# A change to a kernel

A Trainium2 kernel in Tile. Each change is traced through the code before it is run; then its result is given, and at the end why.

## The inputs

From the reference program:

~~~python
D_MODEL = 1024
BATCH = 1
SEQ = 512
DEPTH = 2
DA_HEADS = 4
DA_QK_DIM = 64
DA_V_DIM = 2 * DA_QK_DIM
DA_ROT_DIM = DA_QK_DIM // 4
ROPE_THETA = 500000.0
Q_BLOCK = 128
RET_HEADS = 4
RET_QK_DIM = 32
RET_V_DIM = 2 * RET_QK_DIM
RET_THETA = 10000.0
RET_CHUNK = 128
POOL_GROUPS = 4
POOL_DIM = 64
POOL_WINDOWS = (2, 4, 8, 16)
DA_WIDTH = DA_HEADS * DA_V_DIM
RET_WIDTH = RET_HEADS * RET_V_DIM
POOL_WIDTH = POOL_GROUPS * POOL_DIM
MIX_WIDTH = DA_WIDTH + RET_WIDTH + POOL_WIDTH
SPLIT_SIZES = (DA_HEADS * 2 * DA_QK_DIM, DA_HEADS * 2 * DA_QK_DIM, DA_WIDTH,
               RET_HEADS * RET_QK_DIM, RET_HEADS * RET_QK_DIM, RET_WIDTH, RET_WIDTH,
               POOL_WIDTH)
IN_WIDTH = 2560
D_FF = 2816
CONV_WIDTH = 3
EPS = 1e-6
kernel_name = "hymba_style_diffattn_retention_pool_hybrid"
_drawn_inputs = setup_inputs
def setup_inputs(seed: int = 0) -> dict:
    key = jax.random.key(seed)
    ks = jax.random.split(key, 24)
    f32 = jnp.float32
    def nrm(k, shape, scale):
        return jax.random.normal(k, shape, f32) * scale
    def gain(k, shape):
        return 1.0 + 0.05 * jax.random.normal(k, shape, f32)
    L = DEPTH
    return {
        "x": nrm(ks[0], (BATCH, SEQ, D_MODEL), 1.0),
        "norm_mix_pre": gain(ks[1], (L, D_MODEL)),
        "norm_mix_post": gain(ks[2], (L, D_MODEL)),
        "w_in": nrm(ks[3], (L, D_MODEL, IN_WIDTH), D_MODEL ** -0.5),
        "lambda_q1": nrm(ks[4], (L, DA_QK_DIM), 0.1),
        "lambda_k1": nrm(ks[5], (L, DA_QK_DIM), 0.1),
        "lambda_q2": nrm(ks[6], (L, DA_QK_DIM), 0.1),
        "lambda_k2": nrm(ks[7], (L, DA_QK_DIM), 0.1),
        "diff_subln": gain(ks[8], (L, DA_V_DIM)),
        "ret_norm": gain(ks[9], (L, RET_WIDTH)),
        "pool_w": nrm(ks[10], (L, POOL_GROUPS, POOL_DIM, POOL_DIM), POOL_DIM ** -0.5),
        "pool_scale": 0.5 + 0.1 * jax.random.normal(ks[11], (L, POOL_WIDTH), f32),
        "w_out": nrm(ks[12], (L, MIX_WIDTH, D_MODEL), MIX_WIDTH ** -0.5),
        "norm_mlp_pre": gain(ks[13], (L, D_MODEL)),
        "norm_mlp_post": gain(ks[14], (L, D_MODEL)),
        "w_up": nrm(ks[15], (L, D_MODEL, 2 * D_FF), D_MODEL ** -0.5),
        "conv_w": nrm(ks[16], (L, CONV_WIDTH, 2 * D_FF), CONV_WIDTH ** -0.5),
        "conv_b": nrm(ks[17], (L, 2 * D_FF), 0.02),
        "w_down": nrm(ks[18], (L, D_FF, D_MODEL), D_FF ** -0.5),
    }
def setup_inputs(seed=0):
    import zlib
    import numpy as np
    out = dict(_drawn_inputs(seed))
    spreads = {}
    factors = {}
    for name, (base, spread) in spreads.items():
        noise = np.random.default_rng([zlib.crc32(name.encode()), seed]).standard_normal(out[name].shape)
        drawn = base * np.exp(spread * noise) if base else spread * noise
        out[name] = __import__('jax').numpy.asarray(drawn.astype(out[name].dtype))
    for name, factor in factors.items():
        out[name] = (out[name] * factor).astype(out[name].dtype)
    return out
~~~

## The kernel

This version passes the check below. Parts that the changes do not touch are left out, as marked.

~~~python
# ... lines 1 to 6 stand in the diff
from concourse import mybir
from concourse._compat import with_exitstack
F32 = mybir.dt.float32
F32R = mybir.dt.float32r
I32 = mybir.dt.int32
AF = mybir.ActivationFunctionType
# ... lines 13 to 18 stand in the diff
DEPTH = 2
NT = S // P
KC = D // P
# ... lines 22 to 28 left out
NW = 6
NRAW = 3
_CONST_PARTS = [
    ("ident", 128), ("mask", 128), ("decay", 512), ("xi", 128), ("zeta", 4), ("bm", 4),
# ... lines 33 to 40 left out
_PAR_PARTS = [("conv", 44 * 4), ("gmix", 8), ("gmlp", 8), ("subln", 1), ("retn", 2), ("pools", 2), ("pw", 256)]
_PAR_AT = {}
# ... lines 43 to 47 left out
def _constants():
# ... lines 49 to 65 left out
    pos = np.arange(S, dtype=np.float32)
    for name, rot, theta in (("a", 16, 500000.0), ("r", 32, 10000.0)):
# ... lines 68 to 70 left out
        for f, fn in (("cos", np.cos), ("sin", np.sin)):
            t = fn(ang).reshape(NT, P, half).transpose(1, 0, 2)
# ... lines 73 to 80 left out
def tile_trunk(ctx: ExitStack, tc: tile.TileContext, x, win, wout, wup, wdown, gpost, par, lam, const, out):
    nc = tc.nc
    te, ve, se, ge, sy = nc.tensor, nc.vector, nc.scalar, nc.gpsimd, nc.sync
    one = ctx.enter_context(tc.tile_pool(name="one", bufs=1))
    wp = ctx.enter_context(tc.tile_pool(name="wp", bufs=NW))
    rp = ctx.enter_context(tc.tile_pool(name="rp", bufs=NRAW))
    t4p = ctx.enter_context(tc.tile_pool(name="t4p", bufs=2))
# ... lines 88 to 94 stand in the diff
        return f"{s}_{uid[0]}"
    TAGS = {"m": ["m"] * 4, "x": ["s", "s", "b", "o"]}
    BUFS = {"m": 4, "s": 2, "b": 1, "o": 1}
    def bank(tag, shape=(P, 512)):
        return pp.tile(list(shape), F32, tag=tag, name=nm("ps_" + tag), bufs=BUFS[tag])
    ROLES = {"any": list(range(8)), "p0": [0, 1, 2], "p1": [3, 4], "aT": [5, 6], "on": [7]}
    turn = {r: 0 for r in ROLES}
    def t2(role="any", w=512):
        ring = ROLES[role]
        k = ring[turn[role] % len(ring)]
        turn[role] += 1
        return t2p.tile([P, w], F32, tag=f"t2_{k}", name=nm("t2"), padded_shape=[P, 512])
    def t4():
        return t4p.tile([P, D], F32, tag="t4", name=nm("t4"))
    def small(w):
        return sp.tile([P, w], F32, tag="sm", name=nm("sm"), padded_shape=[P, 16])
    def rot_tmp(w):
        return sp.tile([P, w], F32, tag="rt", name=nm("rt"), bufs=2, padded_shape=[P, 256])
    cst = one.tile([P, NCONST], F32, tag="cst", name="cst")
    def C(name):
        lo, hi = _CONST_AT[name]
        return cst[:, lo:hi]
    ident = C("ident")
    xs = one.tile([P, NT, D], F32, tag="xs", name="xs")
    hth = one.tile([P, KC, S], F32R, tag="hth", name="hth")
    htl = one.tile([P, KC, S], F32R, tag="htl", name="htl")
    units = []
    for l in range(DEPTH):
        for s in range(5):
            for j in range(4):
                units.append((win[l, s, j], ("in", l, j)))
        for k in range(KC):
            units.append((wout[l, k], ("out", l, k)))
# ... lines 128 to 134 left out
    state = {"dma": 0, "split": 0, "free": NW, "space": None}
    params = {}
    def load_params(l):
        t = one.tile([P, NPAR], F32, tag="par", name=nm("par"))
        se.dma_start(t, par[l])
        pr = {k: t[:, lo:hi] for k, (lo, hi) in _PAR_AT.items()}
# ... lines 141 to 149 left out
        ve.tensor_tensor(out=lp.rearrange("p (a d) -> p a d", a=2), in0=lv[:, :, 0, :], in1=lv[:, :, 1, :], op=ALU.mult)
# ... lines 151 to 155 left out
        ve.tensor_tensor(out=nl, in0=le[:, 1:2], in1=le[:, 0:1], op=ALU.subtract)
# ... lines 157 to 159 left out
    def emit_dma():
# ... lines 161 to 164 left out
        r = rp.tile([P, D], F32, tag="raw", name=nm("raw"))
        sy.dma_start(r, units[j][0])
        raws[j] = r
    def emit_split():
        j = state["split"]
# ... lines 170 to 172 left out
        if kind == "out" and i >= KC - 3:
            if state["space"] is None:
                return False
            n = 2 * (i - KC + 3)
            h, lo = state["space"][:, n, :], state["space"][:, n + 1, :]
        else:
            if state["free"] == 0:
                return False
            state["free"] -= 1
            h = wp.tile([P, D], F32R, tag="wh", name=nm("wh"))
            lo = wp.tile([P, D], F32R, tag="wl", name=nm("wl"))
        state["split"] += 1
        r = raws.pop(j)
        if kind == "down":
            se.copy(h, r)
            ve.tensor_tensor(out=lo, in0=r, in1=h.bitcast(F32), op=ALU.subtract)
        else:
            pr = params[l]
            if kind == "out":
                cuts = [(0, D, pr["ws"][:, i:i + 1])]
            else:
                g = pr["gmix" if kind == "in" else "gmlp"]
                cuts = [(c * 512, c * 512 + 512, g[:, 2 * i + c:2 * i + c + 1]) for c in range(2)]
            for a, b, sc in cuts:
                se.activation(h[:, a:b], r[:, a:b], AF.Copy, scale=sc)
# ... lines 198 to 249 stand in the diff
        del halves[j]
        kind, l, i = units[j][1]
        if kind != "out" or i < KC - 3:
            pending.append(2)
    def tick():
        for i in range(len(pending)):
            pending[i] -= 1
        while pending and pending[0] <= 0:
# ... lines 258 to 272 stand in the diff
        ve.tensor_scalar(v, ss, inv_n, EPS, op0=ALU.mult, op1=ALU.add)
        ve.tensor_scalar(hv, ss, 0.5 * inv_n, 0.5 * EPS, op0=ALU.mult, op1=ALU.add)
        ve.tensor_scalar(y.bitcast(I32), v.bitcast(I32), -0.5, RSQRT_MAGIC, op0=ALU.mult, op1=ALU.add)
        for _ in range(3):
            if n == 1:
                ve.tensor_scalar(t, y, y, hv, op0=ALU.mult, op1=ALU.mult)
                ve.tensor_scalar(y, t, 1.5, y, op0=ALU.subtract, op1=ALU.mult)
            else:
                ve.tensor_tensor(out=t, in0=y, in1=y, op=ALU.mult)
                ve.tensor_tensor(out=t, in0=t, in1=hv, op=ALU.mult)
                ve.scalar_tensor_tensor(y, t, 1.5, y, op0=ALU.subtract, op1=ALU.mult)
        return y
    def norm_token(t):
        ss = small(1)
        h = t4()
        se.activation(h, xs[:, t, :], AF.Square, accum_out=ss)
        r = rsqrt(ss, 1, 1.0 / D)
        se.activation(h, xs[:, t, :], AF.Copy, scale=r)
        return h
    def transpose_token(t, h, tags):
        for half in range(2):
            b = bank(tags[half])
            for c in range(4):
                kc = half * 4 + c
                te.transpose(b[:, c * P:(c + 1) * P], h[:, kc * P:(kc + 1) * P], ident)
            bv = b.rearrange("p (c q) -> p c q", c=4)
            dh = hth[:, half * 4:half * 4 + 4, t * P:(t + 1) * P]
            se.copy(dh, bv)
            ve.tensor_tensor(out=htl[:, half * 4:half * 4 + 4, t * P:(t + 1) * P], in0=bv, in1=dh.bitcast(F32), op=ALU.subtract)
    def finish_token(t, ys, gp):
        ss = small(2)
        yg = [t2(), t2()]
        for h in range(2):
            scr = t2()
            se.activation(scr, ys[h], AF.Square, accum_out=ss[:, h:h + 1])
        for h in range(2):
            ve.tensor_tensor(out=yg[h], in0=ys[h], in1=gp[:, h * 512:(h + 1) * 512], op=ALU.mult)
        s1 = small(1)
        ve.tensor_tensor(out=s1, in0=ss[:, 0:1], in1=ss[:, 1:2], op=ALU.add)
        r = rsqrt(s1, 1, 1.0 / D)
        for h in range(2):
            xh = xs[:, t, h * 512:(h + 1) * 512]
            ve.scalar_tensor_tensor(xh, yg[h], r, xh, op0=ALU.mult, op1=ALU.add)
    def load_gain(row):
        g = one.tile([P, D], F32, tag="gain", name=nm("gain"))
# ... lines 318 to 326 stand in the diff
            kc = 2 * j + c
            sl = slice(t * P, (t + 1) * P)
            mm3(ps, hth[:, kc, sl], htl[:, kc, sl], wh[:, c * 512:(c + 1) * 512], wl[:, c * 512:(c + 1) * 512],
                start=(kc == 0), stop=(kc == KC - 1))
    def item_feat(ps, j, ft, u, a=0, b=S):
        wh, wl = halves[u]
        for c in range(2):
            kc = 2 * j + c
            sl = slice(c * 512 + ft * P, c * 512 + (ft + 1) * P)
            mm3(ps[:, a:b], wh[:, sl], wl[:, sl], hth[:, kc, a:b], htl[:, kc, a:b], start=(kc == 0), stop=(kc == KC - 1))
    CHUNKS = {0: (1, range(0, 4)), 1: (2, range(4, 6)), 2: (3, range(6, 7)), 3: (4, range(7, 8))}
    def chunk_tiles(which):
        res = {}
        for w in which:
            tg, ks = CHUNKS[w]
            th = one.tile([P, len(ks), S], F32R, tag=f"ch{tg}", name=nm("ch"))
            tl = one.tile([P, len(ks), S], F32R, tag=f"cl{tg}", name=nm("cl"))
            for c, k in enumerate(ks):
                res[k] = (th, tl, c)
# ... lines 346 to 363 stand in the diff
    emit_dma()
    se.dma_start(cst[:, P:], const[:, P:])
    load_params(0)
    emit_dma()
# ... lines 368 to 383 stand in the diff
    q_order = (0, 1, 2, 3)
    for l in range(DEPTH):
        pr = params[l]
        u0 = unit[0]
        U = one.tile([P, 12 * 512], F32, tag="U", name=nm("U"))
        qT = U[:, 0:2048].rearrange("p (h s) -> p h s", h=4)
        kT = U[:, 2048:4096].rearrange("p (h s) -> p h s", h=4)
        vv = U[:, 4096:6144].rearrange("p (t f) -> p t f", t=4)
        vr = one.tile([P, NT, 256], F32, tag="U4", name=nm("vr"))
        sg = one.tile([P, 2, S], F32, tag="gain", name=nm("sg"))
        rtok = [one.tile([P, 2, 256], F32, tag=f"ch{3 + f}", name=nm("rtok")) for f in range(2)]
        pooled = [one.tile([P, S], F32, tag=f"cl{3 + f}", name=nm("pooled")) for f in range(2)]
        mixc = chunk_tiles([0, 1])
        def rope(src, groups, width, half, cos, sin):
            v = src.rearrange("p (g d) -> p g d", d=width)
            rot = v[:, :, 0:2 * half].rearrange("p g (s e) -> p g s e", s=2)
            n = groups * 2 * half
            shp = [P, groups, 2, half]
            ct, st = rot_tmp(n), rot_tmp(n)
            cv = ct.rearrange("p (g s e) -> p g s e", g=groups, s=2)
            sv = st.rearrange("p (g s e) -> p g s e", g=groups, s=2)
            cb = cos.unsqueeze(1).unsqueeze(1).to_broadcast(shp)
            sb = sin.unsqueeze(1).unsqueeze(1).to_broadcast(shp)
            ve.tensor_tensor(out=cv, in0=rot, in1=cb, op=ALU.mult)
            ve.tensor_tensor(out=sv, in0=rot, in1=sb, op=ALU.mult)
            ve.tensor_tensor(out=v[:, :, 0:half], in0=cv[:, :, 0, :], in1=sv[:, :, 1, :], op=ALU.subtract)
            ve.tensor_tensor(out=v[:, :, half:2 * half], in0=cv[:, :, 1, :], in1=sv[:, :, 0, :], op=ALU.add)
        cosa = C("cosa").rearrange("p (t e) -> p t e", t=NT)
# ... lines 412 to 459 stand in the diff
                          rhs=kT[64 * m:64 * m + 64, h, 0:n], start=True, stop=True)
                ve.tensor_tensor(out=sb[:, n - P:n], in0=sb[:, n - P:n], in1=C("mask"), op=ALU.add)
                ve.tensor_reduce(nm2[:, m:m + 1], sb[:, 0:n], axis=AX.X, op=ALU.max, negate=True)
# ... lines 463 to 470 stand in the diff
            ve.tensor_tensor(out=c2, in0=rc[:, 1:2], in1=pr["nlam"], op=ALU.mult)
# ... lines 472 to 478 stand in the diff
            b = bank("b")
            for k in range(i + 1):
                te.transpose(b[:, k * P:(k + 1) * P], a[:, k * P:(k + 1) * P], ident)
# ... lines 482 to 489 stand in the diff
                o_of[i] = bank("o")
            o = o_of[i]
# ... lines 492 to 498 stand in the diff
                ss = small(4)
                ve.tensor_reduce(ss, sq.rearrange("p (h d) -> p h d", h=4), axis=AX.X, op=ALU.add)
                r = rsqrt(ss, 4, 1.0 / P)
                on = t2("on")
# ... lines 503 to 511 stand in the diff
            dh = th[:, 0:n, i * P:(i + 1) * P]
            se.copy(dh, bv)
            ve.tensor_tensor(out=tl[:, 0:n, i * P:(i + 1) * P], in0=bv, in1=dh.bitcast(F32), op=ALU.subtract)
        def unit_e(i):
# ... lines 516 to 527 stand in the diff
        def ret_1(c):
            tok = rtok[c // 2][:, c % 2, :]
            b = bank("b")
            te.transpose(b[:, 0:P], tok[:, 0:P], ident)
            te.transpose(b[:, P:2 * P], tok[:, P:2 * P], ident)
            w = t4()
            qe, kq, kz = w[:, 0:512], w[:, 512:768], w[:, 768:896]
            ge.memset(qe, 0.0)
            zeta = C("zeta").unsqueeze(2).to_broadcast([P, 4, 32])
            ve.tensor_tensor(out=kz.rearrange("p (h d) -> p h d", h=4), in0=tok[:, 128:256].rearrange("p (h d) -> p h d", h=4), in1=zeta, op=ALU.mult)
            for h in range(4):
                sl = slice(32 * h, 32 * h + 32)
                se.copy(qe[sl, h * P:(h + 1) * P], b[sl, 0:P])
# ... lines 541 to 558 stand in the diff
            if c > 0:
                te.matmul(b[:, 0:256], lhsT=kq[:, P:2 * P], rhs=st_bd[0], start=True, stop=False, skip_group_check=True)
# ... lines 561 to 578 stand in the diff
            ve.tensor_reduce(mu, ob, axis=AX.X, op=ALU.add)
            ve.tensor_scalar(mu, mu, 1.0 / 64, None, op0=ALU.mult)
# ... lines 581 to 588 stand in the diff
            ve.tensor_reduce(ss, sq.rearrange("p (h d) -> p h d", h=4), axis=AX.X, op=ALU.add)
# ... lines 590 to 612 stand in the diff
            def window(dst, src, lag, sl=slice(0, P)):
                ve.tensor_copy(dst[sl, 0:lag], src[sl, 0:lag])
                ve.tensor_tensor(out=dst[sl, lag:S], in0=src[sl, lag:S], in1=src[sl, 0:S - lag], op=ALU.add)
            window(a, u, 1)
            if f == 1:
                window(b2, a, 2)
                window(a, b2, 4)
            window(b2, a, 8 if f else 2, slice(64, 128))
            fx = C("fix").rearrange("p (f e) -> p f e", f=2)
# ... lines 622 to 669 stand in the diff
                banks[s, t] = bank("m")
            u = u0 + 4 * s + j
            (item_feat if s == 4 else item_tok)(banks[s, t], j, t, u)
            if rel:
# ... lines 674 to 688 stand in the diff
                if t not in ys:
# ... lines 690 to 699 stand in the diff
                if hook is not None:
# ... lines 701 to 735 stand in the diff
        conv = pr["conv"].rearrange("p (f c) -> p f c", c=4)
        U2 = one.tile([P, 12, S], F32, tag="U", name=nm("U2"))
        U3 = one.tile([P, 2, S], F32, tag="U4", name=nm("U3"))
        def act32(k):
            return U2[:, k - KC, :] if k < KC + 12 else U3[:, k - KC - 12, :]
        slots = chunk_tiles(range(4))
        gates = {}
        def conv_f(ps, f):
            acc = t2()
            se.activation(acc, ps, AF.Identity, bias=conv[:, f, 3:4], scale=conv[:, f, 2:3])
            ve.scalar_tensor_tensor(acc[:, 1:S], ps[:, 0:S - 1], conv[:, f, 1:2], acc[:, 1:S], op0=ALU.mult, op1=ALU.add)
            ve.scalar_tensor_tensor(acc[:, 2:S], ps[:, 0:S - 2], conv[:, f, 0:1], acc[:, 2:S], op0=ALU.mult, op1=ALU.add)
            return acc
        def up_done(ps, g, ft):
            if ft < 2:
# ... lines 751 to 757 stand in the diff
                gt = gates.pop(k)
                if k < KC:
                    ve.tensor_tensor(out=acc, in0=acc, in1=gt, op=ALU.mult)
                    ah, al, c = slots[k]
                    se.copy(ah[:, c, :], acc)
# ... lines 763 to 769 stand in the diff
            bks = {}
            def up_item(j, ft, a, b, rel, done_):
                if ft not in bks:
                    bks[ft] = bank(tags[ft])
                item_feat(bks[ft], j, ft, u0 + 4 * g + j, a, b)
                if rel:
                    release(u0 + 4 * g + j)
                if done_:
                    up_done(bks[ft], g, ft)
# ... lines 779 to 786 stand in the diff
        split_at = set()
        def prep_act(k):
            if k in slots or k >= NFF:
                return
            dst = (hth, htl, k - KC) if k < 2 * KC else slots[k - 2 * KC]
# ... lines 792 to 798 stand in the diff
                split_at.add(k)
                prep_act(KC + 2 * (k - 2))
                prep_act(KC + 2 * (k - 2) + 1)
# ... lines 802 to 804 left out
        q_order = (2, 3, 0, 1)
        plan = [(k, t) for pair in ((0, 1), (2, 3)) for k in range(2) for t in pair]
# ... lines 807 to 813 stand in the diff
    import concourse.bacc as _bacc
    import concourse.tile as _tile
    from concourse import mybir as _mybir
    from concourse.bass_utils import run_bass_kernel_spmd as _run
    a = {k: _np.asarray(v) for k, v in inputs.items()}
    L = DEPTH
# ... lines 820 to 822 left out
    pw = _np.zeros((L, P, 256), _np.float32)
    for g in range(4):
        r, f = g % 2, g // 2
        pw[:, 64 * r:64 * r + 64, 128 * f + 64 * r:128 * f + 64 * r + 64] = a["pool_w"][:, g]
    lam = _np.concatenate([a["lambda_q1"], a["lambda_k1"], a["lambda_q2"], a["lambda_k2"]], axis=-1)
    par = _np.concatenate([
        conv, cols(a["norm_mix_pre"]), cols(a["norm_mlp_pre"]), a["diff_subln"][:, :, None],
        cols(a["ret_norm"]), cols(a["pool_scale"]), pw], axis=-1)
    win = a["w_in"].reshape(L, 4, 2, P, 5, 512).transpose(0, 4, 1, 3, 2, 5).reshape(L, 5, 4, P, D)
    wup = a["w_up"].reshape(L, 4, 2, P, 2, NG, 256).transpose(0, 5, 1, 3, 2, 4, 6).reshape(L, NG, 4, P, D)
    gpost = _np.stack([a["norm_mix_post"], a["norm_mlp_post"]], axis=1).reshape(2 * L, D)
    feed = {
        "x": a["x"].reshape(S, D), "win": win, "wout": a["w_out"].reshape(L, KC, P, D), "wup": wup,
        "wdown": a["w_down"].reshape(L, NFF, P, D), "gpost": gpost, "par": par, "lam": lam, "cst": _constants(),
# ... lines 837 to 839 left out
    for name, v in feed.items():
        v = _np.ascontiguousarray(v)
        arrays[f"in_{name}"] = v
        args.append(nc.dram_tensor(f"in_{name}", v.shape, _mybir.dt.from_np(v.dtype), kind="ExternalInput").ap())
    args.append(nc.dram_tensor("out_0", (S, D), _mybir.dt.float32, kind="ExternalOutput").ap())
# ... lines 845 to 848 left out
~~~

## The check

Each version is built for the chip and then run in the instruction-level simulator with its race detector on. The run must end, and the outputs must be finite and agree with the reference within bounds. A version can fail by a data race, a semaphore race, a deadlock, NaN or inf, wrong values, a read of memory that it has not written, or a refusal by the build. The simulator fills memory that was never written with NaN and refuses most reads of bytes that still belong to an earlier tile. Tile gives a tile its slot at its first write; tiles of one tag take their slots in the order in which the code first writes them, while other ready work may be reordered; a deadlock over slots is found when the kernel is built. The race detector takes semaphore waits and drains, with what follows from them, as order. Queue order serves between TensorE's matmuls and transposes, except in the row-tile case below; on another engine it does not order a compute instruction's write after an earlier compute instruction's read, whatever the distance. It also counts as data races, when nothing orders them, two engines on one PSUM bank and 32-partition quadrant, reads included; two matmuls from different row tiles of one tiling mode into one bank and quadrant; and two Pool instructions in which different Q7 cores both read or both write the same 16 partitions, the cores being counted from each operand's start partition. A wait on an engine's compute instruction covers its earlier compute instructions. Most reads of SBUF or PSUM bytes last written under another tensor's name are refused, padding included.

## Change 1, to the kernel above

~~~diff
--- before.py
+++ after.py
@@ -1,6 +1,6 @@
 import math
 from collections import deque
-from contextlib import ExitStack
+from contextlib import ExitStack, contextmanager
 import numpy as np
 import concourse.bass as bass
 import concourse.tile as tile
@@ -13,6 +13,7 @@
 ALU = mybir.AluOpType
 AX = mybir.AxisListType
 PSUM = bass.MemoryType.PSUM
+ORDER = mybir.DependencyInfo(mybir.DependencyClass.NoSync, mybir.DependencyReason.SCHED_ONLY)
 P = 128
 D = 1024
 S = 512
@@ -88,7 +89,6 @@
     t2p = ctx.enter_context(tc.tile_pool(name="t2p", bufs=1))
     sp = ctx.enter_context(tc.tile_pool(name="sp", bufs=12))
     pp = ctx.enter_context(tc.tile_pool(name="pp", bufs=1, space=PSUM))
-    pass
     uid = [0]
     def nm(s):
         uid[0] += 1
@@ -198,52 +198,7 @@
                 ve.scalar_tensor_tensor(lo[:, a:b], r[:, a:b], sc, h[:, a:b].bitcast(F32), op0=ALU.mult, op1=ALU.subtract)
         halves[j] = (h, lo)
         emit_dma()
-        chain(clk["p"], A(D), V(D))
         return True
-    clk = {"p": 0.0, "v": 0.0, "s": 0.0}
-    done = {}
-    tasks = []
-    bank_free = {"s": [0.0, 0.0], "b": [0.0], "o": [0.0]}
-    def on_pe(cost, *needs):
-        clk["p"] = max([clk["p"]] + [done[k] for k in needs]) + cost
-        return clk["p"]
-    def chain(t, *ops):
-        for e, c in ops:
-            t = clk[e] = max(clk[e], t + 0.1) + c
-        return t
-    def V(n, small=0):
-        return ("v", 0.2 + n / 960.0 + 0.2 * small)
-    def A(n):
-        return ("s", 0.25 + n / 1400.0)
-    class Task:
-        def __init__(self, key, fn, needs=(), banks=()):
-            self.key, self.fn, self.needs, self.banks = key, fn, list(needs), banks
-        def ready(self):
-            if not all(k in done for k in self.needs):
-                return False
-            t = max([done[k] for k in self.needs] + [sorted(bank_free[b])[n - 1] for b, n in self.banks] + [0.0])
-            return t <= clk["p"]
-        def emit(self):
-            tasks.remove(self)
-            for k in self.needs:
-                force(k)
-            for b, n in self.banks:
-                clk["p"] = max(clk["p"], sorted(bank_free[b])[n - 1])
-            on_pe(0.0, *self.needs)
-            self.fn()
-            assert self.key in done, self.key
-    def frees(b, t):
-        r = bank_free[b]
-        r[r.index(min(r))] = t
-    def force(key):
-        if key not in done:
-            next(t for t in tasks if t.key == key).emit()
-    def side():
-        while True:
-            t = next((t for t in tasks if t.ready()), None)
-            if t is None:
-                return
-            t.emit()
     pending = deque()
     def release(j):
         assert j in halves
@@ -258,15 +213,28 @@
             pending.popleft()
             state["free"] += 1
         emit_split()
-    def main(cost, fn, u, needs=()):
-        side()
-        for k in needs:
-            force(k)
+    STEP = 200
+    clock = [10 * STEP]
+    @contextmanager
+    def at(p):
+        old = tc.cur_priority
+        tc.cur_priority = int(p)
+        yield
+        tc.cur_priority = old
+    line = []
+    def mm(*a, **k):
+        r = te.matmul(*a, **k)
+        if line:
+            tc.add_manual_dep(r.ins, line[-1].ins.name, ORDER, reason="order of main groups")
+        line.append(r)
+        return r
+    def main(fn, u):
         while u not in halves:
             assert emit_split()
-        on_pe(cost, *needs)
-        fn()
-        tick()
+        with at(clock[0]):
+            fn()
+            tick()
+        clock[0] += STEP
     def rsqrt(ss, n, inv_n):
         w = small(4 * n)
         v, hv, y, t = (w[:, i * n:(i + 1) * n] for i in range(4))
@@ -318,9 +286,9 @@
         se.dma_start(g, gpost[row:row + 1, :].to_broadcast([P, D]))
         return g
     def mm3(ps, lh, ll, rh, rl, start, stop):
-        te.matmul(ps, lhsT=lh, rhs=rh, start=start, stop=False)
-        te.matmul(ps, lhsT=lh, rhs=rl, start=False, stop=False)
-        te.matmul(ps, lhsT=ll, rhs=rh, start=False, stop=stop)
+        mm(ps, lhsT=lh, rhs=rh, start=start, stop=False)
+        mm(ps, lhsT=lh, rhs=rl, start=False, stop=False)
+        mm(ps, lhsT=ll, rhs=rh, start=False, stop=stop)
     def item_tok(ps, j, t, u):
         wh, wl = halves[u]
         for c in range(2):
@@ -346,18 +314,6 @@
         return res
     def load_x(t):
         se.dma_start(xs[:, t, :], x[t * P:(t + 1) * P, :])
-    h_tiles = {}
-    def start_token(t):
-        h_tiles[t] = norm_token(t)
-        done["h", t] = 0.0
-    def transpose_task(key, t, tags):
-        def fn():
-            transpose_token(t, h_tiles.pop(t), tags)
-            done[key] = chain(on_pe(0.9), A(512), V(512), V(512))
-            for tg in tags:
-                if tg in bank_free:
-                    frees(tg, done[key])
-        tasks.insert(0, Task(key, fn, [("h", t)], [(b, tags.count(b)) for b in sorted(set(tags)) if b in bank_free]))
     se.dma_start(cst[:, 0:P], const[:, 0:P])
     load_x(0)
     load_x(1)
@@ -368,16 +324,12 @@
     emit_dma()
     load_x(2)
     load_x(3)
-    start_token(0)
-    start_token(1)
     for t in range(2):
-        transpose_task(("hT", 0, t), t, (("s", "s"), ("b", "o"))[t])
-        force(("hT", 0, t))
+        transpose_token(t, norm_token(t), (("s", "s"), ("b", "o"))[t])
     emit_split()
     emit_split()
     for t in (2, 3):
-        start_token(t)
-        transpose_task(("hT", 0, t), t, (("s", "s"), ("b", "o"))[t - 2])
+        transpose_token(t, norm_token(t), (("s", "s"), ("b", "o"))[t - 2])
     for _ in range(NW - 2):
         emit_split()
     unit = [0]
@@ -412,48 +364,35 @@
         sina = C("sina").rearrange("p (t e) -> p t e", t=NT)
         cosr = C("cosr").rearrange("p (t e) -> p t e", t=NT)
         sinr = C("sinr").rearrange("p (t e) -> p t e", t=NT)
-        toks = deque()
-        def qk_done(ps, t, dst, scale, key):
-            while len(toks) >= 2:
-                force(toks.popleft())
+        def qk_done(ps, t, dst, scale):
             tok = t4()[:, 0:512]
             se.copy(tok, ps)
             rope(tok, 8, 64, 8, cosa[:, t, :], sina[:, t, :])
-            done["rope", key] = chain(clk["p"], A(512), V(128), V(128), V(64), V(64))
-            def tr():
+            with at(task_p - STEP):
                 b = bank("b")
                 for h in range(4):
                     te.transpose(b[:, h * P:(h + 1) * P], tok[:, h * P:(h + 1) * P], ident)
                 se.activation(dst[:, :, t * P:(t + 1) * P], b.rearrange("p (h q) -> p h q", h=4), AF.Copy, scale=scale)
-                done[key] = chain(on_pe(0.44), A(512))
-                frees("b", done[key])
-            tasks.insert(0, Task(key, tr, [("rope", key)], [("b", 1)]))
-            toks.append(key)
         def v_done(ps, t):
             se.copy(vv[:, t, :], ps)
-            done["v", l, t] = chain(clk["p"], A(512))
         def r_done(ps, t):
             tok = rtok[t // 2][:, t % 2, :]
             se.copy(tok, ps[:, 0:256])
             se.copy(vr[:, t, :], ps[:, 256:512])
             rope(tok, 8, 32, 16, cosr[:, t, :], sinr[:, t, :])
-            done["r", l, t] = chain(clk["p"], A(256), A(256), V(256), V(256), V(128), V(128))
         def gu_done(ps, ft):
             if ft < 2:
-                th = t2("p1")
-                se.activation(th, ps, AF.Tanh, scale=0.5)
-                ve.scalar_tensor_tensor(sg[:, ft, :], th, 1.0, ps, op0=ALU.add, op1=ALU.mult)
-                done["gu", l, ft] = chain(clk["p"], A(512), V(512))
+                se.activation(sg[:, ft, :], ps, AF.Tanh, scale=0.5)
+                ve.scalar_tensor_tensor(sg[:, ft, :], sg[:, ft, :], 1.0, ps, op0=ALU.add, op1=ALU.mult)
             else:
                 se.copy(pooled[ft - 2], ps)
-                done["gu", l, ft] = chain(clk["p"], A(512))
         pa, aT_of, o_of = {}, {}, {}
+        busy = []
         def unit_a(h, i):
             n = (i + 1) * P
             nm2 = small(2)
             sm2 = small(2)
             ptiles = []
-            t0 = t1 = 0.0
             for m in range(2):
                 sb = bank("s")
                 te.matmul(sb[:, 0:n], lhsT=qT[64 * m:64 * m + 64, h, i * P:(i + 1) * P],
@@ -463,8 +402,6 @@
                 p = t2(f"p{m}")
                 se.activation(p[:, 0:n], sb[:, 0:n], AF.Exp, bias=nm2[:, m:m + 1], accum_out=sm2[:, m:m + 1])
                 ptiles.append(p)
-                t1 = chain(on_pe(n / 597.0), V(128), V(n), A(n + 140))
-                frees("s", t1)
             rc = small(2)
             ve.reciprocal(rc, sm2)
             c2 = small(1)
@@ -472,7 +409,6 @@
             se.activation(ptiles[1][:, 0:n], ptiles[1][:, 0:n], AF.Copy, scale=c2)
             ve.scalar_tensor_tensor(ptiles[0][:, 0:n], ptiles[0][:, 0:n], rc[:, 0:1], ptiles[1][:, 0:n], op0=ALU.mult, op1=ALU.add)
             pa[h, i] = ptiles[0]
-            done["A", l, h, i] = chain(t1, V(0), V(0), A(n), V(n))
         def unit_b(h, i):
             n = (i + 1) * P
             a = pa.pop((h, i))
@@ -482,8 +418,6 @@
             aT = t2("aT")
             se.copy(aT[:, 0:n], b[:, 0:n])
             aT_of[h, i] = aT
-            done["B", l, h, i] = chain(on_pe(0.11 * (i + 1)), A(n))
-            frees("b", done["B", l, h, i])
         def unit_c(h, i):
             aT = aT_of.pop((h, i))
             if h == 0:
@@ -492,7 +426,6 @@
             for k in range(i + 1):
                 te.matmul(o[:, h * P:(h + 1) * P], lhsT=aT[:, k * P:(k + 1) * P], rhs=vv[:, k, h * P:(h + 1) * P],
                           start=(k == 0), stop=(k == i))
-            t = on_pe(0.22 * (i + 1))
             if h == 3:
                 sq = t2("p1")
                 se.activation(sq, o, AF.Square)
@@ -503,9 +436,6 @@
                 ve.tensor_tensor(out=on.rearrange("p (h d) -> p h d", h=4), in0=o.rearrange("p (h d) -> p h d", h=4),
                                  in1=r.unsqueeze(2).to_broadcast([P, 4, P]), op=ALU.mult)
                 o_of[i] = on
-                t = chain(t, A(512), V(512), V(0, 12), V(512))
-                frees("o", t)
-            done["C", l, h, i] = t
         def to_mix(b, kc0, n, i):
             bv = b[:, 0:n * P].rearrange("p (c q) -> p c q", c=n)
             th, tl, _ = mixc[kc0]
@@ -516,12 +446,9 @@
             on = o_of.pop(i)
             b = bank("b")
             for h in range(4):
-                te.transpose(b[:, h * P:(h + 1) * P], on[:, h * P:(h + 1) * P], ident)
+                r = te.transpose(b[:, h * P:(h + 1) * P], on[:, h * P:(h + 1) * P], ident)
+            busy.append(r)
             to_mix(b, 0, 4, i)
-            done["E", l, i] = chain(on_pe(0.44), A(512), V(512))
-            frees("b", done["E", l, i])
-            if i == NT - 1:
-                state["space"] = one.tile([P, 6, D], F32R, tag="U", name=nm("U_w"))
         ret = {}
         st_bd = [None]
         on_of = {}
@@ -541,18 +468,11 @@
             ve.tensor_copy(kq[:, 0:P], b[:, P:2 * P])
             ve.tensor_tensor(out=kq[:, P:2 * P], in0=b[:, 0:P], in1=C("xi"), op=ALU.mult)
             ret[c] = (qe, kq, kz)
-            t = on_pe(0.22)
-            tv = chain(t, V(128), V(128), V(128))
-            t = max(tv, chain(t, A(0), A(0), A(0), A(0)))
-            done["R1", l, c] = t
-            frees("b", t)
         def ret_2(c):
             qe, kq, kz = ret[c]
             b = bank("b")
             te.matmul(b, lhsT=kq[:, 0:P], rhs=qe, start=True, stop=True)
             ve.tensor_tensor(out=qe, in0=b, in1=C("decay"), op=ALU.mult)
-            done["R2", l, c] = chain(on_pe(0.86), V(512))
-            frees("b", done["R2", l, c])
         def ret_3(c):
             ind, kq, kz = ret.pop(c)
             b = bank("b")
@@ -561,18 +481,14 @@
             for h in range(4):
                 te.matmul(b[:, 64 * h:64 * h + 64], lhsT=ind[:, h * P:(h + 1) * P], rhs=vr[:, c, 64 * h:64 * h + 64],
                           start=(c == 0), stop=True, skip_group_check=True)
-            t = on_pe(1.7 + (0.43 if c else 0.0))
             if c < NT - 1:
                 bu = bank("s")
                 te.matmul(bu[:, 0:256], lhsT=kz, rhs=vr[:, c, :], start=True, stop=True)
                 ns = one.tile([P, 256], F32, tag="state", name=nm("state"), bufs=2)
                 bm = C("bm").unsqueeze(2).to_broadcast([P, 4, 64])
                 ve.tensor_tensor(out=ns.rearrange("p (h d) -> p h d", h=4), in0=bu[:, 0:256].rearrange("p (h d) -> p h d", h=4), in1=bm, op=ALU.mult)
-                t = chain(on_pe(0.43), V(256))
-                frees("s", t)
                 if c > 0:
                     ve.scalar_tensor_tensor(ns, st_bd[0], C("cd"), ns, op0=ALU.mult, op1=ALU.add)
-                    t = chain(t, V(256))
                 st_bd[0] = ns
             ob = b[:, 0:256].rearrange("p (h d) -> p h d", h=4)
             mu = small(4)
@@ -581,8 +497,6 @@
             oc = kq
             ov = oc.rearrange("p (h d) -> p h d", h=4)
             ve.tensor_tensor(out=ov, in0=ob, in1=mu.unsqueeze(2).to_broadcast([P, 4, 64]), op=ALU.subtract)
-            t = chain(t, V(256), V(0), V(256))
-            frees("b", t)
             sq = t2("p1", 256)
             se.activation(sq, oc, AF.Square)
             ss = small(4)
@@ -590,23 +504,20 @@
             r = rsqrt(ss, 4, 1.0 / 64)
             ve.tensor_tensor(out=ov, in0=ov, in1=r.unsqueeze(2).to_broadcast([P, 4, 64]), op=ALU.mult)
             on_of[c] = oc
-            done["R3", l, c] = chain(t, A(256), V(256), V(0, 12), V(256))
         def ret_4(c):
             oc = on_of.pop(c)
             b = bank("b")
             for f in range(2):
-                te.transpose(b[:, f * P:(f + 1) * P], oc[:, f * P:(f + 1) * P], ident)
+                r = te.transpose(b[:, f * P:(f + 1) * P], oc[:, f * P:(f + 1) * P], ident)
+            busy.append(r)
             tmp = t2("p1", 256)
             tv = tmp.rearrange("p (f q) -> p f q", f=2)
             sl = slice(c * P, (c + 1) * P)
             ve.tensor_tensor(out=tv, in0=b[:, 0:256].rearrange("p (f q) -> p f q", f=2), in1=sg[:, :, sl], op=ALU.mult)
-            t = chain(on_pe(0.22), V(256))
-            frees("b", t)
             th, tl, _ = mixc[4]
             dh = th[:, :, sl]
             se.copy(dh, tv)
             ve.tensor_tensor(out=tl[:, :, sl], in0=tv, in1=dh.bitcast(F32), op=ALU.subtract)
-            done["R4", l, c] = chain(t, A(256), V(256))
         def pool_f(f):
             u = pooled[f]
             a, b2 = t2("p0"), t2("p0")
@@ -622,48 +533,35 @@
             for sl, w in ((slice(0, 64), a), (slice(64, 128), b2)):
                 ve.tensor_tensor(out=w[sl, 0:16], in0=w[sl, 0:16], in1=fx[sl, f, :], op=ALU.mult)
                 ve.scalar_tensor_tensor(u[sl, :], w[sl, :], C("winv")[sl, f:f + 1], u[sl, :], op0=ALU.mult, op1=ALU.subtract)
-            done["P", l, f] = chain(clk["p"], *([V(512)] * (6 if f else 4)))
         def pool_mm(f):
             b = bank("b")
-            te.matmul(b, lhsT=pr["pw"][:, f * P:(f + 1) * P], rhs=pooled[f], start=True, stop=True)
+            r = te.matmul(b, lhsT=pr["pw"][:, f * P:(f + 1) * P], rhs=pooled[f], start=True, stop=True)
+            busy.append(r)
             mixc.update(chunk_tiles([2 + f]))
             dh, dl, _ = mixc[6 + f]
             se.copy(dh[:, 0, :], b)
             ve.tensor_tensor(out=dl[:, 0, :], in0=b, in1=dh[:, 0, :].bitcast(F32), op=ALU.subtract)
-            done["PM", l, f] = chain(on_pe(0.86), A(512), V(512))
-            frees("b", done["PM", l, f])
-        order = [(h, i) for i in range(NT) for h in range(4)]
-        for n, (h, i) in enumerate(order):
-            if n >= 2:
-                tasks.append(Task(("C", l, *order[n - 2]), lambda a=order[n - 2]: unit_c(*a),
-                                  [("B", l, *order[n - 2])] + [("v", l, t) for t in range(order[n - 2][1] + 1)]
-                                  + ([("C", l, *order[n - 3])] if n >= 3 else [])
-                                  + ([("E", l, order[n - 2][1] - 1)] if order[n - 2][0] == 3 and order[n - 2][1] else []),
-                                  [("o", 1)] if order[n - 2][0] == 0 else []))
-            if n >= 1:
-                tasks.append(Task(("B", l, *order[n - 1]), lambda a=order[n - 1]: unit_b(*a),
-                                  [("A", l, *order[n - 1])] + ([("C", l, *order[n - 3])] if n >= 3 else []), [("b", 1)]))
-            if h == 2 and i > 0:
-                tasks.append(Task(("E", l, i - 1), lambda i=i - 1: unit_e(i), [("C", l, 3, i - 1)], [("b", 1)]))
-            tasks.append(Task(("A", l, h, i), lambda a=(h, i): unit_a(*a),
-                              [(w, l, t) for w in ("tq", "tk") for t in range(i + 1)]
-                              + ([("B", l, *order[n - 3])] if n >= 3 else []) + ([("A", l, *order[n - 1])] if n else []), [("s", 2)]))
-        last = order[-2:]
-        tasks.append(Task(("C", l, *last[0]), lambda: unit_c(*last[0]), [("B", l, *last[0]), ("C", l, 1, 3)]))
-        tasks.append(Task(("B", l, *last[1]), lambda: unit_b(*last[1]), [("A", l, *last[1]), ("C", l, 1, 3)], [("b", 1)]))
-        tasks.append(Task(("C", l, *last[1]), lambda: unit_c(*last[1]), [("B", l, *last[1]), ("C", l, *last[0]), ("E", l, 2)]))
-        tasks.append(Task(("E", l, 3), lambda: unit_e(3), [("C", l, 3, 3)], [("b", 1)]))
-        for c in range(NT):
-            tasks.append(Task(("R4", l, c), lambda c=c: ret_4(c), [("R3", l, c), ("gu", l, 0), ("gu", l, 1)], [("b", 1)]))
-            tasks.append(Task(("R3", l, c), lambda c=c: ret_3(c), [("R2", l, c)] + ([("R3", l, c - 1)] if c else []), [("b", 1), ("s", 1)]))
-            tasks.append(Task(("R2", l, c), lambda c=c: ret_2(c), [("R1", l, c)], [("b", 1)]))
-            tasks.append(Task(("R1", l, c), lambda c=c: ret_1(c), [("r", l, c)] + [("tk", l, t) for t in range(NT)]
-                              + ([("R4", l, c - 2)] if c >= 2 else []), [("b", 1)]))
-        for f in range(2):
-            tasks.append(Task(("PM", l, f), lambda f=f: pool_mm(f), [("P", l, f)] + [("R1", l, c) for c in range(NT)], [("b", 1)]))
-            tasks.append(Task(("P", l, f), lambda f=f: pool_f(f), [("gu", l, 2 + f), ("B", l, 3, 3)]))
-        dones = [lambda ps, t: qk_done(ps, t, qT, 0.125, ("tq", l, t)), lambda ps, t: qk_done(ps, t, kT, 1.0, ("tk", l, t)),
-                 v_done, r_done, gu_done]
+        def attention():
+            for i in range(NT):
+                for h in range(4):
+                    unit_a(h, i)
+                    unit_b(h, i)
+                    unit_c(h, i)
+                unit_e(i)
+        def retention():
+            for c in range(NT):
+                ret_1(c)
+                ret_2(c)
+                ret_3(c)
+        def gated():
+            for c in range(NT):
+                ret_4(c)
+        def pooling():
+            for f in range(2):
+                pool_f(f)
+            for f in range(2):
+                pool_mm(f)
+        dones = [lambda ps, t: qk_done(ps, t, qT, 0.125), lambda ps, t: qk_done(ps, t, kT, 1.0), v_done, r_done, gu_done]
         banks = {}
         def in_item(s, j, t, rel):
             if (s, t) not in banks:
@@ -674,15 +572,25 @@
                 release(u)
             if j == 3:
                 dones[s](banks.pop((s, t)), t)
+        task_p = clock[0] + 16 * STEP
         for s in range(5):
             od = q_order if s == 0 else range(NT)
             for pair in (od[0:2], od[2:4]):
                 for j in range(4):
                     for t in pair:
-                        need = [("hT", 2 * l, t)] if s == 0 else [("hT", 2 * l, x) for x in range(NT)] if s == 4 else []
-                        main(1.3, lambda: in_item(s, j, t, t == od[3]), u0 + 4 * s + j, need)
+                        main(lambda: in_item(s, j, t, t == od[3]), u0 + 4 * s + j)
+                if s == 4:
+                    with at(task_p + (8 + 2 * pair[0]) * STEP):
+                        (pooling if pair[0] else gated)()
+            if s == 2:
+                with at(task_p):
+                    attention()
+                state["space"] = one.tile([P, 6, D], F32R, tag="U", name=nm("U_w"))
+            if s == 3:
+                with at(task_p + 6 * STEP):
+                    retention()
         unit[0] += 20
-        def project(kn, lhs, plan, tags, u0, stage, gain, needs, last=False, hook=None):
+        def project(kn, lhs, plan, tags, u0, gain, last=False, hook=None, after={}):
             ys = {}
             gp = None
             def item(k, t, rel):
@@ -690,10 +598,15 @@
                     ys[t] = [bank(tg) for tg in tags[t]]
                 lh, ll = lhs(k, t)
                 wh, wl = halves[u0 + k]
+                r = None
                 for a, w, first in ((lh, wh, True), (lh, wl, False), (ll, wh, False)):
                     for h in range(2):
-                        te.matmul(ys[t][h], lhsT=a, rhs=w[:, h * 512:(h + 1) * 512],
+                        m = mm(ys[t][h], lhsT=a, rhs=w[:, h * 512:(h + 1) * 512],
                                   start=(k == 0 and first), stop=(k == kn - 1 and w is wh and a is ll))
+                        r = r or m
+                if k == 0:
+                    for x in after.get(t, ()):
+                        tc.add_manual_dep(r.ins, x.ins.name, ORDER, reason="banks")
                 if rel:
                     release(u0 + k)
             for n, (k, t) in enumerate(plan):
@@ -701,35 +614,22 @@
                     hook(k)
                 if k == kn - 1 and gp is None:
                     gp = gain()
-                main(1.3, lambda: item(k, t, all(kk != k for kk, _ in plan[n + 1:])), u0 + k, needs(k, t))
+                main(lambda: item(k, t, all(kk != k for kk, _ in plan[n + 1:])), u0 + k)
                 if k < kn - 1:
                     continue
-                finish_token(t, ys[t], gp)
-                tt = chain(clk["p"], A(600), A(600), V(0), V(0, 9), V(512), V(512))
-                for tg in tags[t]:
-                    if tg in bank_free:
-                        frees(tg, tt)
-                if last:
-                    sy.dma_start(out[t * P:(t + 1) * P, :], xs[:, t, :])
-                else:
-                    if len(h_tiles) >= 2:
-                        force(("hT", stage, next(iter(h_tiles))))
-                    h_tiles[t] = norm_token(t)
-                    done["h", t] = chain(tt, A(D + 140), V(0, 9), A(D))
-                    transpose_task(("hT", stage, t), t, tags[t])
+                with at(clock[0] - STEP):
+                    finish_token(t, ys[t], gp)
+                    if last:
+                        sy.dma_start(out[t * P:(t + 1) * P, :], xs[:, t, :])
+                    else:
+                        transpose_token(t, norm_token(t), tags[t])
         def mix_lhs(k, t):
             a, b, c = mixc[k]
             return a[:, c, t * P:(t + 1) * P], b[:, c, t * P:(t + 1) * P]
-        def mix_needs(k, t):
-            return [("E", l, t)] if k < 4 else [("R4", l, t)] if k < 6 else [("PM", l, k - 6)]
-        def mix_gain():
-            for c in range(NT):
-                force(("R4", l, c))
-            return load_gain(2 * l)
         plan = [(k, t) for k in range(KC) for t in (0, 1)] + [(k, t) for k in range(4) for t in (2, 3)]
         plan += [(k, t) for t in (2, 3) for k in range(4, KC)]
         project(KC, mix_lhs, plan, {0: ("m", "m"), 1: ("m", "m"), 2: ("s", "s"), 3: ("b", "o")},
-                unit[0], 2 * l + 1, mix_gain, lambda k, t: mix_needs(k, t) + [("E", l, NT - 1)] * (k >= KC - 3) + [("R4", l, c) for c in range(NT) if t > 1])
+                unit[0], lambda: load_gain(2 * l), after={2: busy, 3: busy})
         state["space"] = None
         unit[0] += KC
         gain2 = load_gain(2 * l + 1)
@@ -751,7 +651,6 @@
                 acc = conv_f(ps, 2 * g + ft)
                 se.activation(acc, acc, AF.Gelu_apprx_tanh)
                 gates[2 * g + ft] = acc
-                chain(clk["p"], A(512), V(512), V(512), A(512))
             else:
                 k = 2 * g + ft - 2
                 acc = conv_f(ps, NFF + k)
@@ -763,7 +662,6 @@
                     ve.tensor_tensor(out=al[:, c, :], in0=acc, in1=ah[:, c, :].bitcast(F32), op=ALU.subtract)
                 else:
                     ve.tensor_tensor(out=act32(k), in0=acc, in1=gt, op=ALU.mult)
-                chain(clk["p"], A(512), V(512), V(512), V(512))
         u0 = unit[0]
         for g in range(NG):
             tags = ["m"] * 4 if g % 2 == 0 else ["s", "s", "b", "o"]
@@ -779,8 +677,7 @@
             for a, b in ((0, 256), (256, 512)) if g == 0 else ((0, S),):
                 for j in range(4):
                     for ft in range(4):
-                        need = [("hT", 2 * l + 1, t) for t in range(a // P, b // P)] if g == 0 else []
-                        main((b - a) / 394.0, lambda: up_item(j, ft, a, b, b == S and ft == 3, b == S and j == 3), u0 + 4 * g + j, need)
+                        main(lambda: up_item(j, ft, a, b, b == S and ft == 3, b == S and j == 3), u0 + 4 * g + j)
         unit[0] += 4 * NG
         if l + 1 < DEPTH:
             load_params(l + 1)
@@ -792,7 +689,6 @@
             src = act32(k)
             se.copy(dst[0][:, dst[2], :], src)
             ve.tensor_tensor(out=dst[1][:, dst[2], :], in0=src, in1=dst[0][:, dst[2], :].bitcast(F32), op=ALU.subtract)
-            chain(clk["p"], A(512), V(512))
             slots[k] = dst
         def hook(k):
             if k >= 2 and k not in split_at:
@@ -807,7 +703,7 @@
         plan += [(k, t) for k in range(2, NFF - 4) for t in range(NT)]
         plan += [(k, t) for t in q_order for k in range(NFF - 4, NFF)]
         project(NFF, act_lhs, plan, {0: ("s", "s"), 1: ("b", "o"), 2: ("m", "m"), 3: ("m", "m")},
-                unit[0], 2 * l + 2, lambda: gain2, lambda k, t: [], l == DEPTH - 1, hook)
+                unit[0], lambda: gain2, l == DEPTH - 1, hook)
         unit[0] += NFF
 def kernel(**inputs):
     import numpy as _np
~~~

### Trace

1. The hunks, in the diff's order.
   - Imports gain `contextmanager`, and a constant `ORDER` (a NoSync dependency) is added. A `pass` goes.
   - `emit_split` loses a `chain` call. The whole clock model goes: `Task`, `tasks`, `done`, `bank_free`, `force`, `side`.
   - `main` now emits its item under `at(clock[0])`, with `STEP = 200`. `mm` links each main matmul to the previous one by a manual dependency.
   - `mm3` and `project` use `mm`.
   - `start_token` and `transpose_task` go. `transpose_token(t, norm_token(t), ...)` is called directly.
   - `qk_done` transposes at once, at priority `task_p - STEP`. `gu_done` drops its t2 tile and writes the tanh into `sg`.
   - `unit_a` to `unit_e`, `ret_1` to `ret_4`, `pool_f` and `pool_mm` lose their bookkeeping. `busy` collects some TensorE instructions.
   - The task list, with its needs, becomes four functions: `attention`, `retention`, `gated` and `pooling`. They are called after s == 2, after s == 3 and within s == 4.
   - `project` loses `needs` and gains `after`. The MLP part loses its needs.

2. New operands. In `gu_done`, `se.activation(sg[:, ft, :], ps, AF.Tanh, scale=0.5)` writes `sg`, and then `ve.scalar_tensor_tensor(sg[:, ft, :], sg[:, ft, :], 1.0, ps, ...)` reads it back in place at equal positions, with one PSUM input. The Trainium skill's PSUM page allows VectorE one PSUM tensor input, and here there is exactly one. The bytes are written under the same tile name before the read. This closes.

3. `mm` and `line`. Each main matmul depends on the one before it in code order, so the main matmuls stay in program order on TensorE. Side matmuls call `te.matmul` directly and are not in that chain. Does the chain close a cycle with side work? An s == 3 item needs m banks, released by copies of earlier items, and weights from `wp`. None of that needs a side task first. No cycle arises from this alone. Whether `DependencyReason.SCHED_ONLY` and `cur_priority` are accepted is not settled by printed lines.

4. `qk_done`. Tokens come from `t4` with `bufs=2`, one per call, and each is read by transposes emitted in the same call. Trips 1 and 2 take the two slots; trip 3 waits for the transposes of trip 1. Those wait for bank b (one buffer), which was freed by the preceding activation. All releases come from earlier code, so nothing circles.

5. Attention in code order. For (h, i) = (0, 0): `unit_a` takes s twice, a p0 and a p1; `unit_b` takes b and aT; `unit_c` takes o when h == 0. At h = 3 `on` is made, and `unit_e(i)` takes b next. Every tile's last reader stands before the next tile of its tag that would need the slot. At (0, 1) the o bank waits for the `on` computation of i = 0, emitted earlier. The last trip, i = 3, ends with `unit_e(3)`. After it `U_w` takes the U slot once `qT`, `kT` and `vv` are released, all read earlier in code. This closes.

6. Retention. The removed needs must be listed. The old R1 task carried `([("R4", l, c - 2)] if c >= 2 else [])`, so R1 for chunk 2 was emitted only after R4 of chunk 0. The new code is:
   - `retention()`: for c in 0..3, `ret_1(c)`, `ret_2(c)`, `ret_3(c)`.
   - `gated()`: later, inside s == 4, `ret_4(c)` for c in 0..3.

   Which tile spans these? `ret_1` has `w = t4()` and `qe, kq, kz = w[:, 0:512], w[:, 512:768], w[:, 768:896]`. `ret_3` has `oc = kq` and ends `on_of[c] = oc`. `ret_4` reads it: `te.transpose(b[:, f * P:(f + 1) * P], oc[:, f * P:(f + 1) * P], ident)`. So each chunk's t4 tile lives from `ret_1(c)` to `ret_4(c)`.

7. Slots by hand, with `t4p` at `bufs=2` and the single tag "t4". The q/k tokens have released both slots. c = 0: w0 takes one. c = 1: w1 takes the other. c = 2: w2's first write is `ge.memset(qe, 0.0)` or the `kz` product, and it needs w0 or w1 released. Those have their last readers in `ret_4(0)` and `ret_4(1)`, which are emitted after `ret_3(3)`.

8. Can the scheduler pull `ret_4(0)` forward to free w0? Its priority number is larger, but a stalled instruction lets other ready work go first, so lateness in code is not by itself fatal. What else does `ret_4(0)` need? `b = bank("b")`, and `BUFS` gives b one buffer. The b tiles in code order are: `ret_1(0)`, `ret_2(0)`, `ret_3(0)`, the same three for 1, 2 and 3, and then `ret_4(0)`. Tiles of one tag are first written in code order, so `ret_4(0)`'s b comes after those of `ret_1(2)`, `ret_2(2)`, `ret_3(2)` and all of chunk 3.

9. The b tile of `ret_1(2)` is written by `te.transpose(b[:, 0:P], tok[:, 0:P], ident)`, which needs only `rtok`. It is released after `se.copy(qe[sl, h * P:(h + 1) * P], b[sl, 0:P])`, `ve.tensor_copy(kq[:, 0:P], b[:, P:2 * P])` and the `xi` product. All of these write w2, so they wait for a t4 slot.

   The ring is therefore: w2 waits for release of w0 or w1; that waits for `ret_4(0)` or `ret_4(1)`; each of those waits for bank b; bank b is held by `ret_1(2)`, whose readers write w2. No instruction in the ring can go first. Reordering of ready work does not help, since `ret_4`'s b tile cannot precede `ret_1(2)`'s.

10. Could another line break the ring? The t2 tags repeat the constraint: `sq = t2("p1", 256)` in `ret_3(2)` precedes `tmp = t2("p1", 256)` in `ret_4(0)`, on tags t2_3 and t2_4, each with one buffer. Nor does `after={2: busy, 3: busy}` help; it only adds order to project matmuls. The cycle stands in both layers, and already in layer 0.

11. Pooling. `pool_f(0)` and `pool_f(1)` take four p0-ring tiles from three slots, each released by earlier reads. `pool_mm(f)` reads `pooled[f]`, after which `chunk_tiles([2 + f])` takes tags ch3/cl3 or ch4/cl4. ch3 waits for `rtok[0]`, read by `ret_1(0)` and `ret_1(1)`; ch4 waits for `ret_1(3)`, which is behind the ring.

12. Projection gain. `load_gain(2 * l)` shares tag "gain" with `sg`, whose last reader is `ret_4(3)`, earlier in code. By itself this is an ordinary wait; it merely stands behind the same ring.

13. Weighing. The cycle over two t4 slots and one b bank is certain on any schedule under the stated slot rule, and a slot deadlock is found when the kernel is built, before any value or race could appear. No certain earlier refusal shows in printed lines. The forecast is a deadlock, at `ret_1(2)` in layer 0.

Verdict before the run: it deadlocks (chance of passing: 4 in 100).

### Result

The version deadlocked.

~~~text
DeadlockException: Deadlock detected!
Tile par_724_4126 (needed by I-4127, InstDMACopy from kernel.py::139) is waiting for a slot of tag 'par' of pool 'one' (bufs=1); all of that tag's slots are held by par_2_86.
Tile t4_367_1600 (needed by I-1601, InstMemset from kernel.py::462) is waiting for a slot of tag 't4' of pool 't4p' (bufs=2); all of that tag's slots are held by t4_347_1506, t4_357_1552.
Tile gain_428_1990 (needed by I-1991, InstDMACopy from kernel.py::286) is waiting for a slot of tag 'gain' of pool 'one' (bufs=1); all of that tag's slots are held by sg_51_271.
Tile wh_457_2128 (needed by I-2130, InstActivation from kernel.py::197) is waiting for a slot of tag 'wh' of pool 'wp' (bufs=6); all of that tag's slots are held by wh_341_1483, wh_385_1695, wh_399_1796, wh_402_1814, wh_405_1833, wh_425_1916.
Tile raw_459_2134 (needed by I-2135, InstDMACopy from kernel.py::166) is waiting for a slot of tag 'raw' of pool 'rp' (bufs=3); all of that tag's slots are held by raw_421_1896, raw_424_1908, raw_427_1922.
If the tiles on a line above must be live at the same time, raise bufs= for their tag or give some of them another tag.
  line 741, in kernel: with _tile.TileContext(nc) as tc:
~~~

## Trying a fix

Step 9 found it: `t4_367_1600`, chunk 2's work tile, waits at its memset for `t4_347_1506` or `t4_357_1552`, held until `ret_4`. The normalized result needs storage outside `t4p`; `rtok`'s chunk slice is dead after `ret_1(c)` and has the same width, so no buffer is added.

~~~diff
--- before.py
+++ after.py
@@ -495,5 +495,5 @@
             ve.tensor_reduce(mu, ob, axis=AX.X, op=ALU.add)
             ve.tensor_scalar(mu, mu, 1.0 / 64, None, op0=ALU.mult)
-            oc = kq
+            oc = rtok[c // 2][:, c % 2, :]
             ov = oc.rearrange("p (h d) -> p h d", h=4)
             ve.tensor_tensor(out=ov, in0=ob, in1=mu.unsqueeze(2).to_broadcast([P, 4, 64]), op=ALU.subtract)
~~~

Each work tile now ends in `ret_3(c)`, so chunk 2 waits only for chunk 0's earlier readers and bank b stays in code order. `rtok` lives until `ret_4`, which `gated` emits before `pool_mm` takes tags ch3 and ch4. No space is added. The remaining risk is a second fault hidden behind this build failure, in the reordered main groups or the accumulation banks; passing is somewhat more likely than not. Chance of passing: 72 in 100.

The patched version passed the check.

The run confirms the cause and that the build meets no further slot deadlock; the patched version was not run on a chip. The patch cures the fault and keeps the phase split. What it gives up: `pool_mm` takes tags ch3 and ch4 from `rtok`, which was last read in `ret_1` and is now held until the transposes of `ret_4`. The printed code shows no second place to mend.

## Why change 1 failed

The rule is the check's own: a tile takes its slot at its first write, and tiles of one tag are first written in code order. So a t4 tile must not stay live into a phase whose bank b tile comes after those of the chunks that wait for its slot.

Before the change these lines were protected by `([("R4", l, c - 2)] if c >= 2 else [])` among the needs of R1.

On a chip. The build stops while the instructions are being ordered, so no program exists and nothing reaches a chip.

The trace in hindsight. Steps 6 to 9 decided it: the removed need, the two t4 slots, and the single bank b that keeps `ret_4(0)` behind `ret_1(2)`.

Step 10 is false where it says "The t2 tags repeat the constraint": `tmp` in `ret_4(0)` is written after the transposes that last read the t4 tile, so those tags lie outside the ring. Its "The cycle stands in both layers" was not tested for layer 1, since the build stopped with `par_2_86` still held. Step 4 is inexact where it says that bank b "was freed by the preceding activation": before the first trip the last read of bank b is the VectorE subtraction in `transpose_token`, but its conclusion holds.

The doubt in step 3 over `SCHED_ONLY` and `cur_priority` is settled: the first build accepted both and reached slot allocation, and the patched version, which keeps both, passed the check.

To carry over. When a task scheduler's needs are replaced by plain loops split by phase, list each removed need that freed a slot, and count how many tiles of a tag stay live from one phase to the next against its `bufs`. Check also every tag that the releasing code must take, whatever its `bufs`: its tiles are first written in code order, so the releasing code cannot pass an earlier tile of that tag whose first write waits for the slot.
